# A change to a kernel

A Trainium2 kernel in Tile for eight cores. Each change is traced through the code before it is run; then its result is given, and at the end why.

## The inputs

From the reference program:

~~~python
D_MODEL = 2048
BATCH = 1
SEQ = 256
DEPTH = 1
MEM_LEN = 256
HEAD_DIM = 128
H_HGRN = 6
H_FOX = 6
H_MEM = 4
W_HGRN = H_HGRN * HEAD_DIM
W_FOX = H_FOX * HEAD_DIM
W_MEM = H_MEM * HEAD_DIM
D_FF = 128 * ((8 * D_MODEL // 3 + 127) // 128)
CHUNK = 64
Q_BLOCK = 128
N_BRANCH = 3
EPS = 1e-6
IN_SIZES = (W_HGRN, W_HGRN, W_HGRN, W_HGRN,
            W_FOX, W_FOX, W_FOX, H_FOX,
            W_MEM)
IN_COLS = sum(IN_SIZES)
IN_SPLITS = tuple(int(s) for s in np.cumsum(IN_SIZES)[:-1])
kernel_name = "hybrid_hgrn2_fox_mem_macaron"
_drawn_inputs = setup_float32
def setup_float32(seed: int = 0) -> dict:
    key = jax.random.key(0)
    ks = jax.random.split(key, 32)
    L = DEPTH
    def dense(k, fan_in, fan_out):
        return jax.random.normal(k, (L, fan_in, fan_out), jnp.float32) * fan_in ** -0.5
    def gain(k, n):
        return 1.0 + 0.05 * jax.random.normal(k, (L, n), jnp.float32)
    return {
        "x": jax.random.normal(ks[0], (BATCH, SEQ, D_MODEL), jnp.float32),
        "mem": jax.random.normal(ks[1], (BATCH, MEM_LEN, D_MODEL), jnp.float32),
        "ffn1_pre": gain(ks[2], D_MODEL),
        "ffn1_post": gain(ks[3], D_MODEL),
        "ffn1_wg": dense(ks[4], D_MODEL, D_FF),
        "ffn1_wu": dense(ks[5], D_MODEL, D_FF),
        "ffn1_wd": dense(ks[6], D_FF, D_MODEL),
        "mix_pre": gain(ks[7], D_MODEL),
        "mix_post": gain(ks[8], D_MODEL),
        "mem_norm": gain(ks[9], D_MODEL),
        "w_in": dense(ks[10], D_MODEL, IN_COLS),
        "hgrn_lb": 0.1 * jax.random.normal(ks[11], (DEPTH + 1, W_HGRN), jnp.float32),
        "hgrn_gnorm": gain(ks[12], W_HGRN),
        "fox_fb": 1.0 + 0.1 * jax.random.normal(ks[13], (L, H_FOX), jnp.float32),
        "w_mem_kv": dense(ks[14], D_MODEL, 2 * W_MEM),
        "w_hgrn_out": dense(ks[15], W_HGRN, D_MODEL),
        "w_fox_out": dense(ks[16], W_FOX, D_MODEL),
        "w_mem_out": dense(ks[17], W_MEM, D_MODEL),
        "w_gate": dense(ks[18], D_MODEL, N_BRANCH * D_MODEL),
        "w_o": dense(ks[19], D_MODEL, D_MODEL),
        "ffn2_pre": gain(ks[20], D_MODEL),
        "ffn2_post": gain(ks[21], D_MODEL),
        "ffn2_wg": dense(ks[22], D_MODEL, D_FF),
        "ffn2_wu": dense(ks[23], D_MODEL, D_FF),
        "ffn2_wd": dense(ks[24], D_FF, D_MODEL),
    }
def setup_float32(seed=0):
    import zlib
    import numpy as np
    out = dict(_drawn_inputs(seed))
    spreads = {}
    factors = {'mem_norm': 8.0, 'hgrn_lb': 64.0, 'fox_fb': 192.768, 'ffn2_post': 3.498, 'hgrn_gnorm': 8.0}
    for name, (base, spread) in spreads.items():
        noise = np.random.default_rng([zlib.crc32(name.encode()), seed]).standard_normal(out[name].shape)
        drawn = base * np.exp(spread * noise) if base else spread * noise
        out[name] = __import__('jax').numpy.asarray(drawn.astype(out[name].dtype))
    for name, factor in factors.items():
        out[name] = (out[name] * factor).astype(out[name].dtype)
    return out
def setup_inputs():
    return {k: jnp.asarray(v).astype(jnp.bfloat16) for k, v in setup_float32(0).items()}
~~~

## The kernel

This version passes the check below. Parts that the changes do not touch are left out, as marked.

~~~python
from concourse import mybir
import concourse.bass as bass
F32 = mybir.dt.float32
BF16 = mybir.dt.bfloat16
I32 = mybir.dt.int32
U8 = mybir.dt.uint8
ALU = mybir.AluOpType
ACT = mybir.ActivationFunctionType
AX = mybir.AxisListType
ENG = mybir.EngineType
M8 = ("core_a", "core_b", "hbm")
D = 2048
KT = 16
# ... lines 14 to 20 left out
def input_shard_spec():
    col = (None, None, M8)
    row = (None, M8, None)
    return {
        "ffn1_wg": col, "ffn1_wu": col, "ffn1_wd": row,
        "ffn2_wg": col, "ffn2_wu": col, "ffn2_wd": row,
        "w_hgrn_out": col, "w_fox_out": col, "w_mem_out": col,
        "w_o": row, "w_mem_kv": col, "mem": row,
    }
def kernel(tc, ins, outs):
# ... lines 31 to 36 stand in the diff
            tc.sbuf_pool(name="act", bufs=1) as act, \
            tc.sbuf_pool(name="tmp", bufs=1) as tmp, \
            tc.psum_pool(name="ps", bufs=8) as psp:
        def bank(name):
            return psp.tile([128, 512], F32, name=name, tag="bank")
# ... lines 42 to 60 stand in the diff
                    ins[f"ffn{n}_wd"][0, :, :])
        def load_gu(n, kk0, kk1, gt, ut):
            wg, wu, _ = ffn_srcs(n)
# ... lines 64 to 71 stand in the diff
            wd = ffn_srcs(n)[2]
            ts = []
            for j in range(3):
                a = wts.tile([128, 2, D], BF16, name=f"wd{n}_{j}", tag=f"wd{j}")
# ... lines 76 to 82 stand in the diff
        load_gu(1, 0, 1, gt1, ut1)
        SP.dma_start(out=xin[1][:], in_=ins["x"][0, 128:256, :])
        load_gu(1, 1, 8, gt1, ut1)
        w1 = (gt1, ut1, load_wd(1))
        pid = SP.partition_id()
        hd = SP.snap(pid % 6)
# ... lines 89 to 107 stand in the diff
        load(dyn[1:2, :], ins["hgrn_lb"][1:2, bass.ds(hd * 128, 128)])
# ... lines 109 to 121 stand in the diff
        for n, nk in (("w_hgrn_out", 6), ("w_fox_out", 6), ("w_mem_out", 4)):
            load(wot[:, k0:k0 + nk, :], ins[n][0, :, :].rearrange("(k p) c -> p k c", p=128))
            wout.append(wot[:, k0:k0 + nk, :])
# ... lines 125 to 131 stand in the diff
        mixD = wts.tile([128, 2 * FF], BF16, name="mixD", tag="wu6")
# ... lines 133 to 139 stand in the diff
        G.affine_select(out=ident[:], in_=ident[:], compare_op=ALU.not_equal, fill=1.0, base=0,
                        pattern=[[-1, 128]], channel_multiplier=1)
        ones_b = cst.tile([128, 128], BF16, name="ones_b")
        G.memset(ones_b[:], 1.0)
        ones_f = cst.tile([128, 128], F32, name="ones_f")
        G.memset(ones_f[:], 1.0)
        tri_le = cst.tile([128, 128], F32, name="tri_le")
        G.affine_select(out=tri_le[:], in_=ones_f[:], compare_op=ALU.is_ge, fill=0.0, base=0,
                        pattern=[[1, 128]], channel_multiplier=-1)
        ngt = cst.tile([128, 128], F32, name="ngt")
        G.memset(ngt[:], -1.0)
        G.affine_select(out=ngt[:], in_=ngt[:], compare_op=ALU.is_gt, fill=0.0, base=0,
                        pattern=[[-1, 128]], channel_multiplier=1)
        maskneg = cst.tile([128, 128], BF16, name="maskneg")
        G.memset(maskneg[:], 0.0)
# ... lines 155 to 160 stand in the diff
        G.memset(sTs[:], 0.0)
        blk = [act.tile([128, 8, 130], BF16, name=f"blk{h}") for h in range(2)]
        for h in range(2):
            G.memset(blk[h][:], 0.0)
        pid_v = V.partition_id()
        md = V.snap((pid_v + 2) % 4)
        V.tensor_copy(mask01[:], tri_le[:])
        sel = cst.tile([128, 16], BF16, name="sel")
        with nc.allow_low_precision("0/1 selection matrix"):
            V.tensor_reduce(out=sel[:], in_=ident[:].rearrange("p (r t) -> p t r", t=16), axis=AX.X, op=ALU.add)
        def rsqrt(y, v, shape, nm):
            a = tmp.tile(shape, F32, name=f"rs_a{nm}", tag=f"rs_a{shape[1]}", bufs=2)
# ... lines 173 to 189 stand in the diff
                rsqrt(y[:], v[:], [rows, n], nm)
# ... lines 191 to 196 stand in the diff
            for k in range(k0, k1):
                lhs = getu(k)
                for (which, b, c0, wd) in GPACK:
                    src = w[which][k // 2]
                    o = BOFF[(which, c0)]
                    PE.matmul(banks[b][:, o:o + wd], lhs, src[:, k % 2, c0:c0 + wd],
                              start=(k == 0 and o == 0), stop=(k == KT - 1), skip_group_check=True)
        def gu_act(n, h, banks, rstd):
# ... lines 205 to 211 stand in the diff
            return hh
        def gu_T(n, h, hh):
            tp = bankb(f"ht{n}{h}")
            for j in range(6):
                w_ = 128 if j < 5 else 48
                PE.transpose(tp[0:w_, j * 128:(j + 1) * 128], hh[:, j * 128:j * 128 + w_], ident[:])
            hT = tmp.tile([128, 6, 128], BF16, name=f"hT{n}{h}", tag="hT", bufs=2)
            V.tensor_copy(hT[:, 0:3, :], tp[:, 0:384].rearrange("p (j t) -> p j t", j=3))
            S.copy(hT[:, 3:5, :], tp[:, 384:640].rearrange("p (j t) -> p j t", j=2))
            S.copy(hT[0:48, 5, :], tp[0:48, 640:768])
            return hT
        def evac(dst, src, i):
            if i % 2 == 0:
# ... lines 225 to 238 stand in the diff
            return ap.unsqueeze(2).to_broadcast([128, 16, 16])
        def bk(ap):
            return ap.unsqueeze(1).to_broadcast([128, 16, 16])
        def rs_send(st, h, part):
            recv = act.tile([128, D], BF16, name=f"recv{st}{h}", tag=f"recv{h}", padded_shape=[128, 3072])
            with tc.collective(replica_groups=GROUPS, shared_outs=[recv[:]], sems=1, stream=f"s{h}") as cc:
                inc = cc.remote_dma_broadcast_einops(recv[:], part[:], remote_sem=cc.sems[0],
                                                     rearrange="R (S t) c -> S (R t) c")
                cc.wait_inc(cc.sems[0], inc, acquire=[recv[:]])
            return recv
        def rs_norm(st, h, recv, xs, post, pre, how):
            nm = f"{st}{h}"
            ps = bank(f"rs{nm}")
            for k in range(KT):
                PE.matmul(ps[:, k * 16:(k + 1) * 16], recv[:, k * 128:(k + 1) * 128], sel[:], start=True, stop=True)
            hs = ps[:, 0:256].rearrange("p (k t) -> p k t", k=16)
            sq = tmp.tile([128, 16, 16], BF16, name=f"sq{nm}", tag="sq", bufs=2)
            S.activation(sq[:], hs, ACT.Square)
            hg = tmp.tile([128, 16, 16], F32, name=f"hg{nm}", tag="hg")
            V.tensor_tensor(hg[:], hs, bt(halfg[post]), op=ALU.mult)
            yield
            cs = bank(f"cs{nm}")
            for k in range(KT):
                PE.matmul(cs[:, 0:16], ones_b[:], sq[:, k, :], start=(k == 0), stop=(k == KT - 1))
            y = rstd_of(cs[:, 0:16], 128, 1.0 / D, f"a{nm}", how)
            V.tensor_tensor(hg[:], hg[:], bk(y[:]), op=ALU.mult)
            x1 = act.tile([128, 16, 16], F32, name=f"x1{nm}", tag=f"xres{h}", bufs=2)
            V.tensor_tensor(x1[:], hg[:], xs, op=ALU.add)
            ust = act.tile([128, 16, 17], BF16, name=f"us{nm}", tag=f"us{h}")
            us = ust[:, :, 0:16].rearrange("p t k -> p k t")
            if pre is not None:
                sq2 = tmp.tile([128, 16, 16], F32, name=f"sqb{nm}", tag="sq2")
                S.activation(sq2[:], x1[:], ACT.Square)
                V.tensor_tensor(us, x1[:], bt(gv[pre]), op=ALU.mult)
                with nc.allow_low_precision("per-partition partial sums of squares"):
                    V.tensor_reduce(out=ust[:, :, 16:17], in_=sq2[:].rearrange("p k t -> p t k"), axis=AX.X, op=ALU.add)
            else:
                V.tensor_copy(us, x1[:])
                V.tensor_copy(ust[:, :, 16:17], x1[:, 0, :].unsqueeze(2))
            uall = act.tile([128, 8, 16, 17], BF16, name=f"u{nm}", tag=f"u{h}")
            with tc.collective(replica_groups=GROUPS, shared_outs=[uall[:]], sems=1, stream=f"s{h}") as cc:
                inc = cc.remote_dma_broadcast_einops(uall[:], ust[:], remote_sem=cc.sems[0],
                                                     repeat="R p t k -> S p R t k")
                cc.wait_inc(cc.sems[0], inc, acquire=[uall[:]])
            uf = uall[:].rearrange("p r t k -> p (r t) k")
            st_[st, h] = (x1[:], (lambda k: uf[:, :, k]), uf)
        st_ = {}
        def token_rstd(st, h, how):
            uf = st_[st, h][2]
            ps = bank(f"tr{st}{h}")
            PE.matmul(ps[:, 0:1], uf[:, :, 16], ones_b[:, 0:1], start=True, stop=True)
            return rstd_of(ps[:, 0:1], 128, 1.0 / D, f"t{st}{h}", how)
        def run(gen):
            for _ in gen:
                pass
        def sigm(dst, src, nm, n, scale=-1.0):
# ... lines 295 to 303 stand in the diff
            V.tensor_scalar(nr[:], r[:], -1.0, None, op0=ALU.mult)
            st_["r", h], st_["nr", h] = r, nr
            st_["ip", h] = (bank(f"ipa{h}"), bank(f"ipb{h}"))
        def ip_mm(h, k0, k1):
            a, b = st_["ip", h]
            getu = st_["f1", h][1]
            for k in range(k0, k1):
                u = getu(k)
                w = win[k // 2]
                PE.matmul(a[:], u, w[:, k % 2, 0:512], start=(k == 0), stop=(k == KT - 1))
                PE.matmul(b[:, 0:256], u, w[:, k % 2, 512:768], start=(k == 0), stop=(k == KT - 1))
        def ip_send(h):
            a, b = st_["ip", h]
            r = st_["r", h]
# ... lines 318 to 324 stand in the diff
                cc.wait_inc(cc.sems[0], inc, acquire=[ipr[:]])
            st_["ipr", h] = ipr
        def gates(h):
            g1 = bank(f"g1{h}")
            g2 = bank(f"g2{h}")
            getu = st_["f1", h][1]
            for k in range(KT):
                u = getu(k)
                for b in range(3):
                    dst = g1[:, b * 256:(b + 1) * 256] if b < 2 else g2[:, 0:256]
                    PE.matmul(dst, u, wgate[b][:, k, :], start=(k == 0 and b != 1), stop=(k == KT - 1), skip_group_check=True)
                if k % 2 == 1 and k < KT - 1:
                    yield
            nr = st_["nr", h]
            sg = act.tile([128, 3, 256], BF16, name=f"sg{h}")
            sigm(sg[:, 0:2, :].rearrange("p a b -> p (a b)"), g1[:], f"g1{h}", 512, nr[:])
            sigm(sg[:, 2, :], g2[:, 0:256], f"g2{h}", 256, nr[:])
# ... lines 342 to 367 stand in the diff
                inc = cc.remote_dma_broadcast_einops(kvall[:], kvs, remote_sem=cc.sems[0], repeat="R p c -> S p R c")
                cc.wait_inc(cc.sems[0], inc, acquire=[kvall[:]])
            yield
            yield
            mk = act.tile([128, 256], BF16, name="mk")
            mvT = mixG[:, 768:1024]
            V.tensor_copy(mk[:].unsqueeze(1), kvall[:, bass.ds(md, 1), :])
            V.tensor_copy(mvT.unsqueeze(1), kvall[:, bass.ds(md + 4, 1), :])
            tp = bankb("mvt")
            for i in range(2):
                PE.transpose(tp[:, i * 128:(i + 1) * 128], mvT[:, i * 128:(i + 1) * 128], ident[:])
            mv = act.tile([128, 256], BF16, name="mv")
            V.tensor_copy(mv[:], tp[:, 0:256])
            st_["mkv"] = (mk, mv)
            yield
        def softmax(ps, n, nm):
            w = n * 128
            nm_ = tmp.tile([128, 1], F32, name=f"nm{nm}", tag="smx", bufs=2)
            V.tensor_reduce(out=nm_[:], in_=ps[:, 0:w], axis=AX.X, op=ALU.max, negate=True)
            j = 256 if nm[0] == "f" else 0
# ... lines 388 to 394 left out
        def heads(h):
            ipr = st_["ipr", h]
            oT = act.tile([128, 3, 128], BF16, name=f"oT{h}")
            v, hog, fv = ipr[:, 2, 0:128], ipr[:, 3, 0:128], ipr[:, 6, 0:128]
            tp = bankb(f"hT{h}")
# ... lines 400 to 451 left out
            for b in range(n):
                o = psf[:, b * 128:(b + 1) * 128]
                fk_, _, nl_ = st_["fox", b]
# ... lines 455 to 505 left out
            else:
                tp = bankb("kebt")
# ... lines 508 to 510 left out
            ss = tmp.tile([128, 2], F32, name=f"hss{h}", tag="hss", bufs=2)
            junk = tmp.tile([128, 128], BF16, name=f"hjunk{h}", tag="hjunk")
# ... lines 513 to 524 left out
            tp = bankb(f"hot{h}")
# ... lines 526 to 528 left out
            with tc.collective(replica_groups=GROUPS, shared_outs=[oall[:]], sems=1, stream=f"s{h}") as cc:
                inc = cc.remote_dma_broadcast_einops(oall[:], oT[:], remote_sem=cc.sems[0], repeat="R p j t -> S p R j t")
                cc.wait_inc(cc.sems[0], inc, acquire=[oall[:]])
            st_["oall", h] = oall
            yield
        def outproj(h):
            oall, sg = st_["oall", h], st_["sg", h]
            y1 = bank(f"y1{h}")
            y2 = bank(f"y2{h}")
            for b, nk in ((0, 6), (1, 6), (2, 4)):
                dst = y1[:, b * 256:(b + 1) * 256] if b < 2 else y2[:, 0:256]
                for k in range(nk):
                    src = oall[:, k if b < 2 else 2 + k, b, :]
                    PE.matmul(dst, src, wout[b][:, k, :], start=(k == 0 and b != 1), stop=(k == nk - 1), skip_group_check=True)
            m = tmp.tile([128, 3, 256], F32, name=f"mg{h}", tag="silu", padded_shape=[128, 3, 256], bufs=2)
            V.tensor_tensor(m[:, 0:2, :], y1[:].rearrange("p (a b) -> p a b", a=2), sg[:, 0:2, :], op=ALU.mult)
            V.tensor_tensor(m[:, 2, :], y2[:, 0:256], sg[:, 2, :], op=ALU.mult)
            V.tensor_tensor(m[:, 0, :], m[:, 0, :], m[:, 1, :], op=ALU.add)
            mb = tmp.tile([128, 256], BF16, name=f"mb{h}", tag="mb")
            V.tensor_tensor(mb[:], m[:, 0, :], m[:, 2, :], op=ALU.add)
            yield
            tp = bankb(f"mt{h}")
            for j in range(2):
                PE.transpose(tp[:, j * 128:(j + 1) * 128], mb[:, j * 128:(j + 1) * 128], ident[:])
            mT = tmp.tile([128, 2, 128], BF16, name=f"mT{h}", tag="mT")
            V.tensor_copy(mT[:], tp[:, 0:256].rearrange("p (j t) -> p j t", j=2))
            yield
            part = new_part("m", h)
            for c in range(4):
                ps = bank(f"wo{h}{c}")
                for j in range(2):
                    PE.matmul(ps[:], mT[:, j, :], wo[:, j, c * 512:(c + 1) * 512], start=(j == 0), stop=(j == 1))
                evac(part[:, c * 512:(c + 1) * 512], ps[:], c)
            st_["mrecv", h] = rs_send("m", h, part)
            yield
        def finish(h):
            uall = st_["f2", h][2]
            oo = act.tile([128, D], BF16, name=f"outt{h}", tag=f"part{h}")
            for c in range(2):
                ps = bankb(f"fin{h}{c}")
                for k in range(8):
                    PE.transpose(ps[:, k * 128:(k + 1) * 128], uall[:, :, c * 8 + k], ident[:])
                o = oo[:, c * 1024:(c + 1) * 1024]
                evac(o, ps[:], c)
                SP.dma_start(out=out[0, h * 128:(h + 1) * 128, c * 1024:(c + 1) * 1024], in_=o)
        class Fill:
            def __init__(self):
                self.q = []
            def add(self, *gens):
                self.q.extend(gens)
            def run(self, n=10 ** 6):
                while n > 0 and self.q:
                    try:
                        next(self.q[0])
                        n -= 1
# ... lines 584 to 618 stand in the diff
                if k < KT - 2:
                    gu_mm(b1, getx(1), w1, k, k + 2)
# ... lines 621 to 631 stand in the diff
                PE.transpose(xsp[:, k * 32:(k + 1) * 32], xs_in[:, k * 128:(k + 1) * 128], ident[0:32, 0:32])
            xs = []
            for h in range(2):
# ... lines 635 to 650 stand in the diff
            V.tensor_copy(dt[:], dps[:, 0:4])
            lb = cst.tile([128, 4], F32, name="lb")
            lbx = cst.tile([128, 5], F32, name="lbx")
            V.tensor_tensor(lbx[:, 0:1], dt[:, 0:1], dt[:, 1:2], op=ALU.max)
            V.tensor_scalar(lbx[:, 1:3], dt[:, 0:2], lbx[:, 0:1], None, op0=ALU.subtract)
            S.activation(lb[:, 1:3], lbx[:, 1:3], ACT.Exp)
            V.tensor_tensor(lb[:, 3:4], lb[:, 1:2], lb[:, 2:3], op=ALU.add)
            V.reciprocal(lb[:, 3:4], lb[:, 3:4])
            V.tensor_tensor(lb[:, 0:1], lb[:, 1:2], lb[:, 3:4], op=ALU.mult)
            V.tensor_tensor(lbx[:, 3:4], lb[:, 2:3], lb[:, 3:4], op=ALU.mult)
            V.tensor_scalar(lbx[:, 4:5], lbx[:, 3:4], -1.0, None, op0=ALU.mult)
            lb0, lb1, nlb1 = lb[:, 0:1], lbx[:, 3:4], lbx[:, 4:5]
# ... lines 663 to 689 stand in the diff
            fill.run(2)
            next(h1)
            fill.run(2)
            o0 = outproj(0)
            next(o0)
            next(h1)
            next(o0)
            fill.run(1)
            next(h1)
            next(o0)
            fill.run(1)
# ... lines 701 to 743 stand in the diff
~~~

## The check

Each version is built for the chip and then run in the instruction-level simulator with its race detector on. The run must end, and the outputs must be finite and agree with the reference within bounds. A version can fail by a data race, a semaphore race, a deadlock, NaN or inf, wrong values, a read of memory that it has not written, or a refusal by the build. The simulator fills memory that was never written with NaN and refuses most reads of bytes that still belong to an earlier tile. Tile gives a tile its slot at its first write; tiles of one tag take their slots in the order in which the code first writes them, while other ready work may be reordered; a deadlock over slots is found when the kernel is built.

## Change 1, to the kernel above

~~~diff
--- before.py
+++ after.py
@@ -31,6 +31,7 @@
     nc = tc.nc
     out = outs[0]
     V, S, PE, G, SP = nc.vector, nc.scalar, nc.tensor, nc.gpsimd, nc.sync
+    NOSYNC = mybir.DependencyInfo(mybir.DependencyClass.NoSync, mybir.DependencyReason.DATA)
     SYNC = mybir.DependencyInfo(mybir.DependencyClass.Sync, mybir.DependencyReason.DATA)
     with tc.sbuf_pool(name="cst", bufs=1) as cst, \
             tc.sbuf_pool(name="wts", bufs=1) as wts, \
@@ -42,19 +43,20 @@
         def bankb(name):
             return psp.tile([128, 1024], BF16, name=name, tag="bank")
         loads = []
-        DEPTH = 4
-        def load(o, i, **kw):
+        def load(o, i, depth=3, **kw):
             ins_ = SP.dma_start(out=o, in_=i, **kw)
-            if len(loads) >= DEPTH:
-                tc.add_manual_dep(ins_.ins, loads[-DEPTH].ins.name, SYNC, reason="limit outstanding loads")
+            if len(loads) >= depth:
+                tc.add_manual_dep(ins_.ins, loads[-depth].ins.name, SYNC, reason="limit outstanding loads")
             loads.append(ins_)
         xin = [act.tile([128, D], BF16, name=f"xin{h}", tag=f"part{h}") for h in range(2)]
-        SP.dma_start(out=xin[0][:], in_=ins["x"][0, 0:128, :])
-        vecs = cst.tile([128, 128], BF16, name="vecs")
-        vec_names = ["ffn1_pre", "ffn1_post", "mix_pre", "mix_post", "ffn2_pre", "ffn2_post"]
+        for c in range(2):
+            SP.dma_start(out=xin[0][:, c * 1024:(c + 1) * 1024], in_=ins["x"][0, 0:128, c * 1024:(c + 1) * 1024])
+        vec0 = cst.tile([16, 128], BF16, name="vec0")
+        S.dma_start(out=vec0[:], in_=ins["ffn1_pre"][0, :].rearrange("(k p) -> k p", p=128))
+        vecs = cst.tile([80, 128], BF16, name="vecs")
+        vec_names = ["ffn1_post", "mix_pre", "mix_post", "ffn2_pre", "ffn2_post"]
         for i, n in enumerate(vec_names):
-            (S if i % 2 == 0 else G).dma_start(out=vecs[i * 16:(i + 1) * 16, :],
-                                               in_=ins[n][0, :].rearrange("(k p) -> k p", p=128))
+            S.dma_start(out=vecs[i * 16:(i + 1) * 16, :], in_=ins[n][0, :].rearrange("(k p) -> k p", p=128))
         def ffn_srcs(n):
             return (ins[f"ffn{n}_wg"][0, :, :].rearrange("(k p) c -> p k c", p=128),
                     ins[f"ffn{n}_wu"][0, :, :].rearrange("(k p) c -> p k c", p=128),
@@ -64,8 +66,13 @@
             for kk in range(kk0, kk1):
                 a = wts.tile([128, 2, FF], BF16, name=f"wg{n}_{kk}", tag=f"wg{kk}")
                 b = wts.tile([128, 2, FF], BF16, name=f"wu{n}_{kk}", tag=f"wu{kk}")
-                load(a[:], wg[:, 2 * kk:2 * kk + 2, :])
-                load(b[:], wu[:, 2 * kk:2 * kk + 2, :])
+                if n == 1:
+                    load(a[:], wg[:, 2 * kk:2 * kk + 2, :], 6)
+                    load(b[:], wu[:, 2 * kk:2 * kk + 2, :], 6)
+                else:
+                    for q in range(2):
+                        load(a[:, q, :], wg[:, 2 * kk + q, :], 4)
+                        load(b[:, q, :], wu[:, 2 * kk + q, :], 4)
                 gt.append(a)
                 ut.append(b)
         def load_wd(n):
@@ -76,7 +83,11 @@
                 for q in range(2):
                     r0 = j * 256 + q * 128
                     r1 = min(FF, r0 + 128)
-                    load(a[0:r1 - r0, q, :], wd[r0:r1, :])
+                    if n == 1:
+                        load(a[0:r1 - r0, q, :], wd[r0:r1, :], 6)
+                    else:
+                        for e in range(2):
+                            load(a[0:r1 - r0, q, e * 1024:(e + 1) * 1024], wd[r0:r1, e * 1024:(e + 1) * 1024])
                 ts.append(a)
             return ts
         gt1, ut1 = [], []
@@ -89,19 +100,23 @@
         xs_in = act.tile([32, D], BF16, name="xs_in", tag="part1")
         for h in range(2):
             load(xs_in[h * 16:(h + 1) * 16, :], ins["x"][0, bass.ds(pid * 16 + h * 128, 16), :])
+        mem_in = act.tile([128, 512], BF16, name="mem_in", tag="ipr0", padded_shape=[128, 1040])
+        mem_g = act.tile([128, 512], BF16, name="mem_g", tag="ipr1", padded_shape=[128, 1040])
+        load(mem_in[:], ins["mem"][0, :, :].rearrange("t (q c) -> (t q) c", q=4))
+        for q in range(4):
+            load(mem_g[bass.ds(q, 32, step=4), :], ins["mem_norm"][0, q * 512:(q + 1) * 512].partition_broadcast(32))
+        wkv = wts.tile([128, 4, 4, 128], BF16, name="wkv")
+        for q in range(2):
+            load(wkv[:, 2 * q:2 * q + 2, :, :],
+                 ins["w_mem_kv"][0, q * 1024:(q + 1) * 1024, :].rearrange("(q p j) c -> p q (j c)", q=2, j=4))
         win = []
         c_in = nc.s_assert_within(SP.snap(pid * 768 - (pid // 7) * 250), 0, 5126)
         wsrc = ins["w_in"][0, :, bass.ds(c_in, 768)].rearrange("(k p) c -> p k c", p=128)
         for q in range(8):
             t = wts.tile([128, 2, 768], BF16, name=f"win{q}")
-            load(t[:], wsrc[:, q * 2:q * 2 + 2, :])
+            for e in range(2):
+                load(t[:, e, :], wsrc[:, q * 2 + e, :], 4)
             win.append(t)
-        memb = wts.tile([128, 2, D], BF16, name="memb", tag="wd0")
-        mem_in, mem_g = memb[0:32, 0, :], memb[0:32, 1, :]
-        load(mem_in, ins["mem"][0, :, :])
-        load(mem_g, ins["mem_norm"][0, :].partition_broadcast(32))
-        wkv = wts.tile([128, KT, 128], BF16, name="wkv")
-        load(wkv[:], ins["w_mem_kv"][0, :, :].rearrange("(p k) c -> p k c", k=KT))
         dyn = cst.tile([16, 128], BF16, name="dyn")
         G.memset(dyn[:], 0.0)
         load(dyn[0:1, :], ins["hgrn_lb"][0:1, bass.ds(hd * 128, 128)])
@@ -109,13 +124,16 @@
         load(dyn[2:3, :], ins["hgrn_gnorm"][0:1, bass.ds(hd * 128, 128)])
         fb1 = cst.tile([128, 1], BF16, name="fb1")
         load(fb1[:], ins["fox_fb"][0, bass.ds(hd, 1)].partition_broadcast(128))
-        wgate = []
-        for b in range(3):
+        memall = wts.tile([128, 8, 4, 32, 4], BF16, name="memall", tag="wgate0")
+        wgate = [None] * 3
+        def load_gate(b):
             t = wts.tile([128, KT, 256], BF16, name=f"wgate{b}")
             gsrc = ins["w_gate"][0, :, bass.ds(pid * 256 + b * D, 256)].rearrange("(k p) c -> p k c", p=128)
-            for q in range(2):
-                load(t[:, q * 8:(q + 1) * 8, :], gsrc[:, q * 8:(q + 1) * 8, :])
-            wgate.append(t)
+            for q in range(4):
+                load(t[:, q * 4:(q + 1) * 4, :], gsrc[:, q * 4:(q + 1) * 4, :])
+            wgate[b] = t
+        load_gate(1)
+        load_gate(2)
         wout = []
         wot = wts.tile([128, KT, 256], BF16, name="wout")
         k0 = 0
@@ -125,7 +143,8 @@
             k0 += nk
         wo = wts.tile([128, 2, D], BF16, name="wo")
         for q in range(2):
-            load(wo[:, q, :], ins["w_o"][0, q * 128:(q + 1) * 128, :])
+            for e in range(2):
+                load(wo[:, q, e * 1024:(e + 1) * 1024], ins["w_o"][0, q * 128:(q + 1) * 128, e * 1024:(e + 1) * 1024])
         mixA = wts.tile([128, FF], F32, name="mixA", tag="wg7")
         mixB = wts.tile([128, FF], F32, name="mixB", tag="wu7")
         mixC = wts.tile([128, FF], F32, name="mixC", tag="wg6")
@@ -133,7 +152,6 @@
         mixE = wts.tile([128, FF], F32, name="mixE", tag="wg5")
         mixF = wts.tile([128, 2 * FF], BF16, name="mixF", tag="wu5")
         mixG = wts.tile([128, 2 * FF], BF16, name="mixG", tag="wg4")
-        memall = wts.tile([128, 8, KT, 32], BF16, name="memall", tag="wd2")
         kvall = wts.tile([128, 8, 256], BF16, name="kvall", tag="wd1", padded_shape=[128, 8, 512])
         ident = cst.tile([128, 128], BF16, name="ident")
         G.memset(ident[:], 0.0)
@@ -155,6 +173,11 @@
         G.affine_select(out=maskneg[:], in_=maskneg[:], compare_op=ALU.is_ge, fill=-1e30, base=0,
                         pattern=[[-1, 128]], channel_multiplier=1)
         mask01 = cst.tile([128, 128], U8, name="mask01")
+        b4 = cst.tile([128, 128], F32, name="b4")
+        G.affine_select(out=b4[:], in_=ones_f[:], compare_op=ALU.is_ge, fill=0.0, base=0,
+                        pattern=[[-4, 32], [0, 4]], channel_multiplier=1)
+        G.affine_select(out=b4[:], in_=b4[:], compare_op=ALU.is_ge, fill=0.0, base=3,
+                        pattern=[[4, 32], [0, 4]], channel_multiplier=-1)
         eps_t = cst.tile([128, 1], F32, name="eps_t")
         G.memset(eps_t[:], EPS)
         sTs = act.tile([128, 128], BF16, name="sT")
@@ -173,17 +196,18 @@
             yi = tmp.tile(shape, I32, name=f"rs_i{nm}", tag=f"rs_i{shape[1]}", bufs=2)
             V.tensor_single_scalar(yi[:], v.bitcast(I32), 1, op=ALU.logical_shift_right)
             V.tensor_scalar(y.bitcast(I32), yi[:], -1.0, float(0x5F3759DF), op0=ALU.mult, op1=ALU.add)
-            for _ in range(3):
+            for _ in range(2):
                 V.scalar_tensor_tensor(out=a[:], in0=y, scalar=-0.5, in1=y, op0=ALU.mult, op1=ALU.mult)
                 V.tensor_tensor(a[:], a[:], v, op=ALU.mult)
                 V.scalar_tensor_tensor(out=y, in0=a[:], scalar=1.5, in1=y, op0=ALU.add, op1=ALU.mult)
+        last_exp = {}
         def rstd_of(ss, rows, scale, nm, how):
             n = ss.shape[-1]
             y = act.tile([rows, n], F32, name=f"rstd{nm}") if n == 1 else tmp.tile([rows, n], F32, name=f"cy{nm}", tag="cy", bufs=2)
             if how == "act":
                 v = tmp.tile([rows, n], F32, name=f"v{nm}", tag=f"rv{n}_{rows}", bufs=2)
                 S.activation(v[:], ss, ACT.Ln, scale=scale, bias=eps_t[0:rows, :])
-                S.activation(y[:], v[:], ACT.Exp, scale=-0.5)
+                last_exp[nm] = S.activation(y[:], v[:], ACT.Exp, scale=-0.5)
             else:
                 v = tmp.tile([rows, n], F32, name=f"v{nm}", tag=f"rv{n}_{rows}", bufs=2)
                 V.tensor_scalar(v[:], ss, scale, EPS, op0=ALU.mult, op1=ALU.add)
@@ -191,6 +215,12 @@
             return y
         GPACK = [(0, 0, 0, 512), (0, 1, 512, 176), (1, 1, 0, 336), (1, 2, 336, 352)]
         BOFF = {(0, 0): 0, (0, 512): 0, (1, 0): 176, (1, 336): 0}
+        last_silu = []
+        def act_set(name, after=None):
+            i = S.preload_act_table_set(name)
+            if after is not None:
+                tc.add_manual_dep(i.ins, after.ins.name, NOSYNC, reason="table switch after the last use of the old set")
+            return i
         def gu_banks(n, h):
             return [bank(f"gu{n}{h}{i}") for i in range(3)]
         def gu_mm(banks, getu, w, k0, k1):
@@ -205,7 +235,7 @@
             s = tmp.tile([128, FF], F32, name=f"s{n}{h}", tag="silu", padded_shape=[128, 768], bufs=2)
             hh = tmp.tile([128, FF], BF16, name=f"hh{n}{h}", tag="hh", bufs=2)
             S.activation(s[:, 0:512], banks[0][:], ACT.Silu, scale=rstd[:])
-            S.activation(s[:, 512:688], banks[1][:, 0:176], ACT.Silu, scale=rstd[:])
+            last_silu.append(S.activation(s[:, 512:688], banks[1][:, 0:176], ACT.Silu, scale=rstd[:]))
             for c0, c1, ap in ((0, 336, banks[1][:, 176:512]), (336, 688, banks[2][:, 0:352])):
                 V.scalar_tensor_tensor(out=hh[:, c0:c1], in0=ap, scalar=rstd[:], in1=s[:, c0:c1],
                                        op0=ALU.mult, op1=ALU.mult)
@@ -225,14 +255,18 @@
                 S.copy(dst, src)
             else:
                 V.tensor_copy(dst, src)
-        def down_c(n, h, hT, w, part, c):
+        def down(n, h, hT, w, part):
             wd = w[2]
-            ps = bank(f"dn{n}{h}{c}")
-            for j in range(6):
-                kp = 128 if j < 5 else 48
-                PE.matmul(ps[:], hT[0:kp, j, :], wd[j // 2][0:kp, j % 2, c * 512:(c + 1) * 512],
-                          start=(j == 0), stop=(j == 5))
-            evac(part[:, c * 512:(c + 1) * 512], ps[:], c)
+            for c in range(4):
+                ps = bank(f"dn{n}{h}{c}")
+                for j in range(6):
+                    kp = 128 if j < 5 else 48
+                    PE.matmul(ps[:], hT[0:kp, j, :], wd[j // 2][0:kp, j % 2, c * 512:(c + 1) * 512],
+                              start=(j == 0), stop=(j == 5))
+                    if j == 2:
+                        yield
+                evac(part[:, c * 512:(c + 1) * 512], ps[:], c)
+                yield
         def new_part(nm, h):
             return act.tile([128, D], BF16, name=f"part{nm}{h}", tag=f"part{h}")
         def bt(ap):
@@ -295,9 +329,9 @@
             e = tmp.tile([128, n], F32, name=f"e{nm}", tag="silu" if n == 512 else f"sg{n}", bufs=2 if n == 512 else 1,
                          padded_shape=[128, 768 if n == 512 else n])
             S.activation(e[:], src, ACT.Exp, scale=scale)
-            V.tensor_scalar(e[:], e[:], 1.0, None, op0=ALU.add)
-            with nc.allow_low_precision("gate in bf16"):
-                V.reciprocal(dst, e[:])
+            V.tensor_scalar(e[:], e[:], 1e38, 1.0, op0=ALU.min, op1=ALU.add)
+            S.activation(e[:], e[:], ACT.Ln)
+            S.activation(dst, e[:], ACT.Exp, scale=-1.0)
         def ip_start(h):
             r = token_rstd("f1", h, "act")
             nr = act.tile([128, 1], F32, name=f"nr{h}")
@@ -318,7 +352,7 @@
             S.activation(blk[h][:, 0:4, 0:128], a[:].rearrange("p (s c) -> p s c", s=4), ACT.Copy, scale=r[:])
             V.tensor_scalar(blk[h][:, 4:6, 0:128], b[:, 0:256].rearrange("p (s c) -> p s c", s=2), r[:], None, op0=ALU.mult)
             V.tensor_scalar(blk[h][:, 0:6, 128:129], a[:, 250:256].unsqueeze(2), r[:], None, op0=ALU.mult)
-            ipr = act.tile([128, 8, 130], BF16, name=f"ipr{h}")
+            ipr = act.tile([128, 8, 130], BF16, name=f"ipr{h}", tag=f"ipr{h}")
             with tc.collective(replica_groups=GROUPS, shared_outs=[ipr[:]], sems=1, stream=f"s{h}") as cc:
                 inc = cc.remote_dma_broadcast_einops(ipr[:], blk[h][:], remote_sem=cc.sems[0],
                                                      rearrange="R p S c -> S p R c")
@@ -342,26 +376,30 @@
             st_["sg", h] = sg
             yield
         def mem_prep():
-            ss = tmp.tile([32, 2], F32, name="mss")
-            for c in range(2):
-                S.activation(mixF[0:32, 0:1024], mem_in[:, c * 1024:(c + 1) * 1024], ACT.Square, accum_out=ss[:, c:c + 1])
-            V.tensor_tensor(ss[:, 0:1], ss[:, 0:1], ss[:, 1:2], op=ALU.add)
-            y = rstd_of(ss[:, 0:1], 32, 1.0 / D, "mem", "act")
-            V.scalar_tensor_tensor(out=mem_in, in0=mem_in, scalar=y[:], in1=mem_g, op0=ALU.mult, op1=ALU.mult)
+            ss = tmp.tile([128, 1], F32, name="mss")
+            V.memset(ss[:], 0.0)
+            junk = mixF[:, 0:512]
+            S.activation(junk, mem_in[:], ACT.Square, accum_out=ss[:])
+            ps = bank("mss")
+            PE.matmul(ps[:, 0:1], b4[:], ss[:], start=True, stop=True)
+            y = rstd_of(ps[:, 0:1], 128, 1.0 / D, "mem", "dve")
+            V.scalar_tensor_tensor(out=mem_in[:], in0=mem_in[:], scalar=y[:], in1=mem_g[:], op0=ALU.mult, op1=ALU.mult)
         def mem_T():
             ps = bankb("memT")
-            mv_ = mem_in.rearrange("t (p k) -> t p k", k=KT)
-            for k in range(KT):
-                PE.transpose(ps[:, k * 32:(k + 1) * 32], mv_[:, :, k], ident[0:32, 0:32])
-            ms = mixG[:, 0:512].rearrange("p (k t) -> p k t", k=KT)
-            V.tensor_copy(ms, ps[:, 0:512].rearrange("p (k t) -> p k t", k=KT))
+            mv_ = mem_in[:].rearrange("t (p j) -> t p j", j=4)
+            for j in range(4):
+                PE.transpose(ps[:, j * 128:(j + 1) * 128], mv_[:, :, j], ident[:])
+            ms = mixG[:, 0:512]
+            V.tensor_copy(ms, ps[:, 0:512])
             with tc.collective(replica_groups=GROUPS, shared_outs=[memall[:]], sems=1, stream="m") as cc:
-                inc = cc.remote_dma_broadcast_einops(memall[:], ms, remote_sem=cc.sems[0], repeat="R p k t -> S p R k t")
+                mf = memall[:].rearrange("p r j t q -> p r (j t q)")
+                inc = cc.remote_dma_broadcast_einops(mf, ms, remote_sem=cc.sems[0], repeat="R p x -> S p R x")
                 cc.wait_inc(cc.sems[0], inc, acquire=[memall[:]])
         def mem_kv():
             ps = bank("kv")
             for k in range(KT):
-                PE.matmul(ps[:, 0:256], wkv[:, k, :], memall[:, :, k, :], start=(k == 0), stop=(k == KT - 1))
+                q, j = k // 4, k % 4
+                PE.matmul(ps[:, 0:256], wkv[:, q, j, :], memall[:, :, j, :, q], start=(k == 0), stop=(k == KT - 1))
             kvs = mixG[:, 512:768]
             V.tensor_copy(kvs, ps[:, 0:256])
             with tc.collective(replica_groups=GROUPS, shared_outs=[kvall[:]], sems=1, stream="m") as cc:
@@ -584,35 +622,48 @@
                     except StopIteration:
                         self.q.pop(0)
         with tc.manual_schedule(engines={ENG.PE, ENG.Pool}):
+            vt = cst.tile([128, 96], F32, name="vt")
+            gv = {n: vt[:, i * 16:(i + 1) * 16] for i, n in enumerate(vec_names)}
+            gv["ffn1_pre"] = vt[:, 80:96]
+            act_set("silu_and_others")
+            xT, rstd0 = [], []
+            def x_T(h, c):
+                ps = bankb(f"tp{h}{c}")
+                for k in range(8):
+                    kk = c * 8 + k
+                    PE.transpose(ps[:, k * 128:(k + 1) * 128], xin[h][:, kk * 128:(kk + 1) * 128], ident[:])
+                return ps
+            def x_evac(h, c, ps):
+                V.tensor_tensor(xT[h][:, c * 8:(c + 1) * 8, :], ps[:].rearrange("p (k t) -> p k t", k=8),
+                                gv["ffn1_pre"][:, c * 8:(c + 1) * 8].unsqueeze(2).to_broadcast([128, 8, 128]), op=ALU.mult)
+            for h in range(2):
+                xT.append(act.tile([128, KT, 128], BF16, name=f"xT{h}", tag=f"u{h}", padded_shape=[128, 17, 128]))
             vps = bankb("vps")
-            PE.transpose(vps[:, 0:96], vecs[0:96, :], ident[0:96, 0:96])
-            vt = cst.tile([128, 96], F32, name="vt")
-            V.tensor_copy(vt[:], vps[:, 0:96])
-            gv = {n: vt[:, i * 16:(i + 1) * 16] for i, n in enumerate(vec_names)}
+            PE.transpose(vps[:, 0:16], vec0[:], ident[0:16, 0:16])
+            V.tensor_copy(vt[:, 80:96], vps[:, 0:16])
+            x_evac(0, 0, x_T(0, 0))
+            x_evac(0, 1, x_T(0, 1))
+            def getx(h):
+                return lambda k: xT[h][:, k, :]
+            b0, b1 = gu_banks(1, 0), gu_banks(1, 1)
+            gu_mm(b0, getx(0), w1, 0, 2)
+            x_evac(1, 0, x_T(1, 0))
+            gu_mm(b0, getx(0), w1, 2, 4)
+            x_evac(1, 1, x_T(1, 1))
+            vps = bankb("vps1")
+            PE.transpose(vps[:, 0:80], vecs[:], ident[0:80, 0:80])
+            V.tensor_copy(vt[:, 0:80], vps[:, 0:80])
             halfg = {}
             for n in ("ffn1_post", "ffn2_post"):
                 t = cst.tile([128, 16], F32, name=f"half_{n}")
                 V.tensor_scalar(t[:], gv[n], 0.5, None, op0=ALU.mult)
                 halfg[n] = t[:]
             halfg["mix_post"] = gv["mix_post"]
-            xT, rstd0 = [], []
             for h in range(2):
-                t = act.tile([128, KT, 128], BF16, name=f"xT{h}", tag=f"u{h}", padded_shape=[128, 17, 128])
                 ss = tmp.tile([128, 1], F32, name=f"ss{h}", tag="rr_ss", bufs=2)
-                S.activation(t[:].rearrange("p k t -> p (k t)"), xin[h][:], ACT.Square, accum_out=ss[:])
+                junk = act.tile([128, D], BF16, name=f"xjunk{h}", tag=f"recv{h}", padded_shape=[128, 3072])
+                S.activation(junk[:], xin[h][:], ACT.Square, accum_out=ss[:])
                 rstd0.append(rstd_of(ss[:], 128, 1.0 / D, f"x{h}", "dve"))
-                for c in range(2):
-                    ps = bankb(f"tp{h}{c}")
-                    for k in range(8):
-                        kk = c * 8 + k
-                        PE.transpose(ps[:, k * 128:(k + 1) * 128], xin[h][:, kk * 128:(kk + 1) * 128], ident[:])
-                    V.tensor_tensor(t[:, c * 8:(c + 1) * 8, :], ps[:].rearrange("p (k t) -> p k t", k=8),
-                                    gv["ffn1_pre"][:, c * 8:(c + 1) * 8].unsqueeze(2).to_broadcast([128, 8, 128]), op=ALU.mult)
-                xT.append(t)
-            def getx(h):
-                return lambda k: xT[h][:, k, :]
-            b0, b1 = gu_banks(1, 0), gu_banks(1, 1)
-            gu_mm(b0, getx(0), w1, 0, 4)
             gu_mm(b1, getx(1), w1, 0, 4)
             for k in range(4, KT, 2):
                 gu_mm(b0, getx(0), w1, k, k + 2)
@@ -621,11 +672,16 @@
             hh0 = gu_act(1, 0, b0, rstd0[0])
             gu_mm(b1, getx(1), w1, KT - 2, KT)
             hh1 = gu_act(1, 1, b1, rstd0[1])
+            act_set("natural_log_exp_and_others", last_silu[-1])
+            mem_prep()
             hT0 = gu_T(1, 0, hh0)
+            parts = [new_part("f1", 0), new_part("f1", 1)]
+            d0 = down(1, 0, hT0, w1, parts[0])
+            next(d0)
+            next(d0)
             hT1 = gu_T(1, 1, hh1)
-            parts = [new_part("f1", 0), None]
-            for c in range(4):
-                down_c(1, 0, hT0, w1, parts[0], c)
+            mem_T()
+            run(d0)
             recv0 = rs_send("f1", 0, parts[0])
             xsp = bankb("xsp")
             for k in range(KT):
@@ -635,16 +691,15 @@
                 t = act.tile([128, 16, 16], F32, name=f"xs{h}", tag=f"xres{h}", bufs=2)
                 V.tensor_copy(t[:], xsp[:, 0:512].rearrange("p (k h t) -> p k h t", k=16, h=2)[:, :, h, :])
                 xs.append(t[:])
-            parts[1] = new_part("f1", 1)
-            for c in range(3):
-                down_c(1, 1, hT1, w1, parts[1], c)
+            d1 = down(1, 1, hT1, w1, parts[1])
+            for _ in range(4):
+                next(d1)
             g0 = rs_norm("f1", 0, recv0, xs[0], "ffn1_post", "mix_pre", "act")
             next(g0)
-            down_c(1, 1, hT1, w1, parts[1], 3)
+            next(d1)
+            run(g0)
+            run(d1)
             recv1 = rs_send("f1", 1, parts[1])
-            run(g0)
-            mem_prep()
-            mem_T()
             dps = bankb("dps")
             PE.transpose(dps[:, 0:16], dyn[:], ident[0:16, 0:16])
             dt = cst.tile([128, 4], F32, name="dt")
@@ -663,27 +718,33 @@
             gn = dt[:, 2:3]
             fb = cst.tile([128, 1], F32, name="fb")
             V.tensor_copy(fb[:], fb1[:])
+            mkv = mem_kv()
+            next(mkv)
+            load_gate(0)
             gt2, ut2 = [], []
             load_gu(2, 0, 4, gt2, ut2)
             ip_start(0)
-            ip_mm(0, 0, 8)
+            ip_mm(0, 0, 4)
             g1 = rs_norm("f1", 1, recv1, xs[1], "ffn1_post", "mix_pre", "act")
             next(g1)
-            ip_mm(0, 8, 10)
+            ip_mm(0, 4, 6)
             run(g1)
-            ip_mm(0, 10, 16)
+            ip_mm(0, 6, 16)
             ip_send(0)
+            run(mkv)
+            ip_start(1)
+            ip_mm(1, 0, 8)
+            h0 = heads(0)
+            next(h0)
+            ip_mm(1, 8, 12)
+            next(h0)
+            ip_mm(1, 12, 16)
+            ip_send(1)
             fill = Fill()
-            mkv = mem_kv()
-            next(mkv)
-            ip_start(1)
-            ip_mm(1, 0, 16)
-            ip_send(1)
-            run(mkv)
             fill.add(gates(0), gates(1))
             load_gu(2, 4, 5, gt2, ut2)
             wd2 = load_wd(2)
-            for _ in heads(0):
+            for _ in h0:
                 fill.run(1)
             h1 = heads(1)
             next(h1)
@@ -701,43 +762,43 @@
             for _ in h1:
                 fill.run(1)
             load_gu(2, 5, 8, gt2, ut2)
-            fill.run()
-            run(o0)
-            o1 = outproj(1)
-            next(o1)
-            next(o1)
             g0 = rs_norm("m", 0, st_["mrecv", 0], st_["f1", 0][0], "mix_post", "ffn2_pre", "act")
             next(g0)
+            fill.run()
+            run(g0)
+            o1 = outproj(1)
             run(o1)
-            run(g0)
             w2 = (gt2, ut2, wd2)
             rt0 = token_rstd("m", 0, "dve")
             b0 = gu_banks(2, 0)
-            gu_mm(b0, st_["m", 0][1], w2, 0, 8)
+            gu_mm(b0, st_["m", 0][1], w2, 0, 4)
             g1 = rs_norm("m", 1, st_["mrecv", 1], st_["f1", 1][0], "mix_post", "ffn2_pre", "act")
             next(g1)
-            gu_mm(b0, st_["m", 0][1], w2, 8, 10)
+            gu_mm(b0, st_["m", 0][1], w2, 4, 6)
             run(g1)
-            gu_mm(b0, st_["m", 0][1], w2, 10, KT)
+            gu_mm(b0, st_["m", 0][1], w2, 6, KT)
+            act_set("silu_and_others", last_exp["am1"])
             hh0 = gu_act(2, 0, b0, rt0)
             rt1 = token_rstd("m", 1, "dve")
             b1 = gu_banks(2, 1)
-            gu_mm(b1, st_["m", 1][1], w2, 0, 6)
+            gu_mm(b1, st_["m", 1][1], w2, 0, 4)
             hT0 = gu_T(2, 0, hh0)
-            gu_mm(b1, st_["m", 1][1], w2, 6, KT)
+            gu_mm(b1, st_["m", 1][1], w2, 4, KT)
             hh1 = gu_act(2, 1, b1, rt1)
+            act_set("natural_log_exp_and_others", last_silu[-1])
             parts = [new_part("f2", 0), new_part("f2", 1)]
-            for c in range(4):
-                down_c(2, 0, hT0, w2, parts[0], c)
+            run(down(2, 0, hT0, w2, parts[0]))
             recv0 = rs_send("f2", 0, parts[0])
             hT1 = gu_T(2, 1, hh1)
-            for c in range(3):
-                down_c(2, 1, hT1, w2, parts[1], c)
-            g0 = rs_norm("f2", 0, recv0, st_["m", 0][0], "ffn2_post", None, "dve")
+            d1 = down(2, 1, hT1, w2, parts[1])
+            for _ in range(4):
+                next(d1)
+            g0 = rs_norm("f2", 0, recv0, st_["m", 0][0], "ffn2_post", None, "act")
             next(g0)
-            down_c(2, 1, hT1, w2, parts[1], 3)
+            next(d1)
+            run(g0)
+            run(d1)
             recv1 = rs_send("f2", 1, parts[1])
-            run(g0)
             finish(0)
-            run(rs_norm("f2", 1, recv1, st_["m", 1][0], "ffn2_post", None, "dve"))
+            run(rs_norm("f2", 1, recv1, st_["m", 1][0], "ffn2_post", None, "act"))
             finish(1)
~~~

### Trace

**Step 1. Hunks in order.**
- NOSYNC added.
- `load` takes `depth` (default 3). `xin[0]` arrives in two halves. `vec0` [16,128] splits off `vecs` [80,128], all on ACT's queue.
- `load_gu`, `load_wd` and `win` loads are split differently.
- `mem_in`/`mem_g` become [128,512] in act tags `ipr0`/`ipr1`. `wkv` is [128,4,4,128]. `memall` moves from tag `wd2` to `wgate0`. `load_gate(b)` is called for 1 and 2, and later for 0.
- `b4` is a 4x4 block-diagonal fp32 matrix.
- `rsqrt` drops to two iterations. `last_exp`, `last_silu` and `act_set` are added.
- `down` becomes a generator. `sigm` uses min, Ln, Exp. `ipr` gets an explicit tag.
- `mem_prep`, `mem_T`, `mem_kv` use the new layout.
- The schedule is reordered: x transposes, memory work, `heads(0)`, output projection, both FFN tails.

**Step 2. Loads and vectors.** `loads[-depth]` exists whenever `len(loads) >= depth` and always names an earlier load, so these edges alone form no cycle. `vec0` goes to `vt[:, 80:96]`, and `gv["ffn1_pre"] = vt[:, 80:96]`. The five other names sit at 0..80, written from `vps[:, 0:80]`. `x_evac(0, 0, ...)` follows the copy of columns 80:96; `halfg` follows the copy of 0:80. All written before read.

**Step 3. Memory layout by hand.** The shard of `mem` is 32 rows; `t (q c) -> (t q) c` puts row t, feature q*512+c, on partition 4t+q. `mem_g[bass.ds(q, 32, step=4), :]` for q=0..3 covers partitions 0,4,..124 up to 3,7,..127: all 128 written, each partition once, with the partition step in dim 0.
The transpose for j takes columns p*4+j, giving `ps[p, j*128+4t+q]`. `memall` is [p, r, j, t, q], and `mf` flattens (j t q) = j*128+4t+q, so it agrees. In `mem_kv`, k=0 is q=0,j=0; k=7 is q=1,j=3; k=15 is q=3,j=3. The `wkv` load gives row (2·outer+q)*512+p*4+j. Both sides name feature q*512+4p+j. The token order is (r,t) as before.

**Step 4. Does the `wkv` transfer have agreeing shapes?** The destination is `wkv[:, 2 * q:2 * q + 2, :, :]` = [128,2,4,128]; the source is [128,2,512]. The element order agrees, because j and c are contiguous on both sides, and the counts match at 1024 per partition. Whether the builder demands identical shapes is not shown on the printed lines and the Trainium skill does not say; it remains a small risk.

**Step 5. `b4` and the statistic.** First select keeps p-4i>=0, second 3-p+4i>=0: ones where p//4 == i, over 32x4 columns. The pattern covers 128 columns, matching the tile's size. `PE.matmul(ps[:, 0:1], b4[:], ss[:])` is fp32 by fp32 into PSUM and sums the four quarters of a row. `ss` is memset, then takes the accumulator. `rstd_of(..., "dve")` reads PSUM on VectorE as its one tensor input. Legal.

**Step 6. Slots shared by tag.** `wgate0`: `memall` holds 8*4*32*4 = 4096 elements and the gate 16*256 = 4096. `memall` is written in `mem_T`, read in the first `next(mkv)`, and only then does `load_gate(0)` write. Every peer's write has landed by `cc.wait_inc`. `mem_kv` waits for none of the SP loads behind that wait, so no cycle.
`ipr0`/`ipr1`: 1040 elements each; `mem_in` is last read in `mem_T` and `mem_g` in `mem_prep`, both before `ip_send(0)`.
`mixF` (`wu5`) and `mixG` (`wg4`) are now written after `gu_act(1, 1, ...)`, past the last `gu_mm`. `kvall` (`wd1`) is written after `run(d1)`. `xjunk` in `recv{h}` precedes `rs_send`. `xs_in` in `part1` is transposed before `d1` evacuates into `parts[1]`.

**Step 7. PSUM.** There are eight slots. In the opening, `b0` takes 3, then `tp10`, `tp11`, `vps1` pass through and `b1` takes 3: 6 held plus transients that VectorE frees. `down` yields at j==2 with one open bank; with `rs` and `cs` that is 3. `ipa1`/`ipb1` add 2 during the first two steps of `heads(0)`; `gates` held 2 there before. In the second FFN `b1` (3), `ht` and `rt1` follow `b0`: 8 at most, with `b0` freed by `gu_act`. The bank use inside `heads` is left out, but the added load is no larger than before.

**Step 8. Are the gates ready for `outproj(0)`?** `gates` yields at k=1,3,..13 (seven), then once at its end: eight units set `sg`. Formerly N units ran in the `heads(0)` loop, plus 2+2; now two yields of `h0` are spent earlier, so N-2+4. Six yields in `heads` suffice. The count of yields is in lines left out, so this cannot be settled; fewer than six would give a missing key at build.

**Step 9. Generators.** `outproj` yields three times; the printed `next(o0)` calls are three, the third past `st_["mrecv", 0]`. So dropping `run(o0)` loses nothing. `fill.run()` precedes `run(g0)`, so the gates finish reading `u0` before `um0` takes that slot. `next(g0)` writes `hg`, which no other rs_norm touches until `run(g0)`. For `d1`: 4 nexts finish c=0,1; one opens c=2; `run(d1)` ends c=2,3 before `rs_send`.

**Step 10. Activation tables and numbers.** `last_exp["am1"]` comes from `rs_norm("m", 1, ..., "act")`, run before `act_set`. `last_silu[-1]` exists at both uses. ScalarE is not manually ordered, so could an Exp pass the preload? A missing function would give a wrong, smooth result, yet the Trainium skill (ScalarE: Activation LUTs) states that the back end puts a load before each activation needing one. `sigm` takes the min with 1e38 before Ln; exp(-ln(1+e)) is the sigmoid. Two Newton steps bring about 3% to 0.2% to roughly 5e-6, far below bf16.

**Step 11. Collective order.** Stream `m` now sends before `s0`, in the same code order on every core. Its inputs, `mem_in` and the weights, depend on no stream `s0` data, so no cross-core cycle appears.

**Step 12. Weighing.** No certain fault was found. Remaining risks are the `wkv` shape pairing and the yield count of `heads`, both build-time. The riskiest new access is `load_gate(0)` over `memall`; it is closed by `next(mkv)` before it and `cc.wait_inc(cc.sems[0], inc, acquire=[memall[:]])`. The forecast is that the version passes.

Verdict before the run: it passes the check (chance of passing: 77 in 100).

### Result

The version passed the check.

## Why change 1 passed

A near version deadlocked:

~~~text
concourse.bass_interp.DeadlockException: Deadlock detected!
Tile memall_229 (needed by I-591, InstRemoteDMABroadcastHostgenTriggerAnt from kernel.py::392) is waiting for a slot of tag 'wgate0' of pool 'wts' (bufs=1); all of that tag's slots are held by wgate0_240.
Tile wg2_4_1018 (needed by I-1020, InstDMACopy from kernel.py::47) is waiting for a slot of tag 'wg4' of pool 'wts' (bufs=1); all of that tag's slots are held by mixG_260.
Tile wd2_0_1024 (needed by I-1025, InstDMACopy from kernel.py::47) is waiting for a slot of tag 'wd0' of pool 'wts' (bufs=1); all of that tag's slots are held by wd1_0_154.
[cut]
~~~

From that version to this one:

~~~diff
--- before.py
+++ after.py
@@ -104,6 +104,6 @@
         mem_g = act.tile([128, 512], BF16, name="mem_g", tag="ipr1", padded_shape=[128, 1040])
         load(mem_in[:], ins["mem"][0, :, :].rearrange("t (q c) -> (t q) c", q=4))
-        load(mem_g[:].rearrange("(t q) c -> t q c", q=4),
-             ins["mem_norm"][0, :].rearrange("(q c) -> q c", q=4).partition_broadcast(32))
+        for q in range(4):
+            load(mem_g[bass.ds(q, 32, step=4), :], ins["mem_norm"][0, q * 512:(q + 1) * 512].partition_broadcast(32))
         wkv = wts.tile([128, 4, 4, 128], BF16, name="wkv")
         for q in range(2):
@@ -127,5 +127,5 @@
         memall = wts.tile([128, 8, 4, 32, 4], BF16, name="memall", tag="wgate0")
         wgate = [None] * 3
-        for b in (1, 2, 0):
+        def load_gate(b):
             t = wts.tile([128, KT, 256], BF16, name=f"wgate{b}")
             gsrc = ins["w_gate"][0, :, bass.ds(pid * 256 + b * D, 256)].rearrange("(k p) c -> p k c", p=128)
@@ -133,4 +133,6 @@
                 load(t[:, q * 4:(q + 1) * 4, :], gsrc[:, q * 4:(q + 1) * 4, :])
             wgate[b] = t
+        load_gate(1)
+        load_gate(2)
         wout = []
         wot = wts.tile([128, KT, 256], BF16, name="wout")
@@ -719,4 +721,5 @@
             mkv = mem_kv()
             next(mkv)
+            load_gate(0)
             gt2, ut2 = [], []
             load_gu(2, 0, 4, gt2, ut2)
~~~

The risky spot is tag `wgate0`, which has one slot in pool `wts` (bufs=1) and two tenants: `memall` and the gate tile for b=0. Tile hands out a tag's slot in the order of first writes in the code. `memall` is first written by the broadcast in `mem_T()` and last read by the matmuls of `mem_kv` up to its first yield, reached by `next(mkv)`. `load_gate(0)` stands right after that `next(mkv)`, so the gate's first write follows both.

The near version looped `for b in (1, 2, 0):` near the top, so the gate's loads were written before `mem_T()` and took the slot first. Its message shows this: `memall_229` waits for `wgate0`, held by `wgate0_240`. The gate is released only after `gates` has read it, and the printed order puts `next(mkv)`, whose matmuls read `memall`, ahead of `gates`; PE is manually scheduled, so that order stands. Hence a cycle. The lines on `wg4` and `wd0` are likely consequences: `mixG_260` and `wd1_0_154` stay held behind the same stall.

The rule is the stated slot rule, confirmed by the message. The `mem_g` hunk in the same diff is unrelated to these tags; the near version's own `mem_g` load did not figure in the printed message.

On a chip. No chip run of this version is shown, and a pass in the simulator leaves that open.

The trace in hindsight. The forecast was right. Step 6 decided it: it placed `memall` before `load_gate(0)` on `wgate0` and named `next(mkv)` as the point between them; the near version has that `next(mkv)` too, but its gate loads stand before it. The step credits `cc.wait_inc` itself with the landing of the peers' writes; that call only declares the count, and it is the matmuls of `mem_kv`, as later reads of `memall`, that wait for it. Step 7's count for the opening stands, since it already lets `b1` take its slots after the transients. Its claim that `gates` held 2 banks during the first two steps of `heads(0)` is false for the first: the old loop reached the first yield of `heads(0)` before any `fill.run(1)`, so `gates` held none there, and `ipa1`/`ipb1` add 2 to that step. The bank use inside `heads`, and the yield count of step 8, rested on left-out lines. The pass settles the doubts of step 4 (`wkv` shapes) and step 8 (gates ready in time) for the builder and simulator only.

To carry over. When a change lets two tiles share a one-slot tag, check that the second tile's first write stands in the code after the last read of the first, generators advanced by hand included, or that this read does not wait behind work that needs the second tile.
